# A change to a kernel

A Trainium2 kernel in raw Bass. Each change is traced through the code before it is run; then its result is given, and at the end why.

## The inputs

From the reference program:

~~~python
D_MODEL = 1024
BATCH = 1
SEQ = 1024
DEPTH = 1
N_META = 16
RMS_EPS = 1e-6
MASK_VALUE = -1e30
LB_FLOOR = 1e-30
S5_WIDTH = D_MODEL // 4
S5_GROUP_CH = 16
S5_GROUPS = S5_WIDTH // S5_GROUP_CH
S5_STATE = 64
S5_DT_MIN = 1e-3
S5_DT_MAX = 1e-1
HGRN_WIDTH = D_MODEL // 4
HGRN_HEADS = 4
HGRN_HEAD_DIM = HGRN_WIDTH // HGRN_HEADS
HGRN_CHUNK = 64
ATTN_WIDTH = D_MODEL // 2
ATTN_HEADS = 4
ATTN_V_DIM = ATTN_WIDTH // ATTN_HEADS
ATTN_QK_DIM = ATTN_V_DIM // 2
ATTN_BLOCK = 128
ROPE_THETA = 10000.0
MIX_WIDTH = S5_WIDTH + HGRN_WIDTH + ATTN_WIDTH
IN_SECTION_WIDTHS = (S5_WIDTH, HGRN_WIDTH, HGRN_WIDTH, HGRN_WIDTH, HGRN_WIDTH, ATTN_WIDTH, ATTN_WIDTH, ATTN_WIDTH)
IN_WIDTH = sum(IN_SECTION_WIDTHS)
MOE_GROUPS = 4
MOE_EXPERTS_PER_GROUP = 4
MOE_EXPERTS = MOE_GROUPS * MOE_EXPERTS_PER_GROUP
MOE_TOP_K = 2
MOE_FF = 512
kernel_name = 'hymba_s5_hgrn2_diffattn_hmoe'
~~~

The reference program's inputs, by name, type and shape:

~~~text
x: float32 [1, 1024, 1024]
meta_tokens: float32 [16, 1024]
norm_mix_g: float32 [1, 1024]
w_in: float32 [1, 1024, 2816]
s5_lambda_re: float32 [1, 16, 64]
s5_lambda_im: float32 [1, 16, 64]
s5_log_dt: float32 [1, 16]
s5_b_re: float32 [1, 16, 64, 16]
s5_b_im: float32 [1, 16, 64, 16]
s5_c_re: float32 [1, 16, 16, 64]
s5_c_im: float32 [1, 16, 16, 64]
s5_d: float32 [1, 256]
s5_w_glu: float32 [1, 256, 512]
hgrn_lower_bounds: float32 [1, 256]
hgrn_norm_g: float32 [1, 64]
diff_lambda_q1: float32 [1, 64]
diff_lambda_k1: float32 [1, 64]
diff_lambda_q2: float32 [1, 64]
diff_lambda_k2: float32 [1, 64]
diff_subln_g: float32 [1, 128]
w_out: float32 [1, 1024, 1024]
norm_ffn_g: float32 [1, 1024]
moe_w_group: float32 [1, 1024, 4]
moe_b_group: float32 [1, 4]
moe_w_expert: float32 [1, 1024, 16]
moe_b_expert: float32 [1, 16]
moe_w_gate: float32 [1, 16, 1024, 512]
moe_w_up: float32 [1, 16, 1024, 512]
moe_w_down: float32 [1, 16, 512, 1024]
final_norm_g: float32 [1024]
~~~

## The kernel

This version passes the check below. Parts that the changes do not touch are left out, as marked.

~~~python
from contextlib import ExitStack
import numpy as np
import concourse.bass as bass
from concourse import mybir
F32 = mybir.dt.float32
I32 = mybir.dt.int32
ACT = mybir.ActivationFunctionType
ALU = mybir.AluOpType
AX = mybir.AxisListType
P = 128
D = 1024
KD = D // P
META = 16
X = 1024
L = META + X
NT = X // P
EPS = 1e-6
S5_G, S5_C, S5_N = 16, 16, 64
S5_T = P // S5_C
S5_K = L // S5_T
S5_KM = META // S5_T
# ... lines 22 to 25 left out
SCALE = 64 ** -0.5
NG, NPG, NE, FF = 4, 4, 16, 512
SLOTS = X * 2
NB = (SLOTS + NE * (P - 1)) // P
LEAST = SLOTS // P
NB += NB % 2
C_ID, C_MASK, C_TRI, C_ONES, C_HM = 0, 128, 256, 384, 512
C_TOK, C_DESC4, C_J9, C_128J, C_SG, C_IOTAB = 896, 912, 916, 928, 936, 937
# ... lines 34 to 44 stand in the diff
    c[:, C_TRI:C_TRI + P] = i[:, None] < i[None, :]
    c[:, C_ONES:C_ONES + P] = 1.0
    s, t = (i % HC)[:, None], np.arange(HC)[None, :]
    for lv in range(HL):
# ... lines 49 to 53 left out
        c[:, C_HM + lv * HC:C_HM + (lv + 1) * HC] = m
    c[:, C_TOK:C_TOK + NT] = P * np.arange(NT)[None, :] + i[:, None]
    c[:, C_DESC4:C_DESC4 + 4] = [4, 3, 2, 1]
    c[:, C_J9:C_J9 + 9] = np.arange(9)
# ... lines 58 to 63 stand in the diff
    c[:, C_COS:C_COS + L] = np.concatenate([cos] * 4)
    c[:, C_SIN:C_SIN + L] = np.concatenate([-sin, sin, -sin, sin])
    return c
class Chain:
    def __init__(self, eng, sem):
        self.eng, self.sem, self.n = eng, sem, 0
# ... lines 70 to 73 left out
def build(nc, a, out, stage=99):
    ctx = ExitStack()
    with ctx:
        def sem(name):
            return ctx.enter_context(nc.semaphore(name))
        con = ctx.enter_context(nc.sbuf_tensor("con", [P, C_END], F32))
# ... lines 80 to 82 left out
        ps = ctx.enter_context(nc.psum_tensor("ps", [P, 8, 512], F32))
        def view(off, *shape):
            n = int(np.prod(shape))
            v = mem[:, off:off + n]
            if len(shape) == 2:
                v = v.rearrange("p (a b) -> p a b", a=shape[0])
            if len(shape) == 3:
# ... lines 90 to 95 stand in the diff
        oU = oHF + 2 * L
        oHQ = oU + 2 * L
        oAQ = oHQ + 2 * X
        oC = oAQ + 4 * X
        V = view(oV, 9, 1024)
        AK, HF, AQ, HQ = view(oAK, 4, L), view(oHF, 2, L), view(oAQ, 4, X), view(oHQ, 2, X)
        UP = view(oU, 2, S5_T, S5_K)
        XT = view(oC, KD, L)
        oW = oC + KD * L
        WR = [view(oW + i * 4096, KD, 512) for i in range(2)]
        oX = oW + 2 * 4096
        XN = view(oX, 3, 1024)
        JUNK = view(oX + 3072, 1024)
        SSQ, VAR, SD, RSTD = (sml[:, i * 9:i * 9 + 9] for i in range(4))
        params_loaded = sem("params_loaded")
        x_loaded = [sem(f"x_loaded{i}") for i in range(3)]
        w_loaded = [sem(f"w_loaded{i}") for i in range(6)]
        ssq_ready, var_ready, sd_ready, xn_ready = sem("ssq_ready"), sem("var_ready"), sem("sd_ready"), sem("xn_ready")
# ... lines 114 to 119 stand in the diff
        jobs = []
        for m in range(2):
            for c in range(3):
                jobs.append((0, "u", m, c))
        for m in range(2):
            for c in (1, 2):
                jobs.append((0, "hq", m, c))
        for m in range(2):
            for c in range(3):
                jobs.append((1, "hf", m, c))
        for t in range(9):
            jobs.append((2, "vl", 0, t))
        for t in range(9):
            jobs.append((3, "vr", 0, t))
        for m in range(4):
            for c in (1, 2):
                jobs.append((4, "aq", m, c))
        for m in range(4):
            for c in range(3):
                jobs.append((5, "ak", m, c))
        last_of = {j[0]: n + 1 for n, j in enumerate(jobs)}
        first_of = {}
# ... lines 142 to 147 stand in the diff
            return (0, META) if t == 0 else (META + P * (t - 1), META + P * t)
        ye_d = nc.dram_tensor("ye_d", (NB * P, D), F32, kind="Internal").ap()
# ... lines 150 to 169 stand in the diff
                sp.dma_start(WR[slot][:, :, 0:hi - lo],
                             a["w_in"].rearrange("(k p) n -> p k n", p=P)[:, :, lo:hi]).then_inc(w_loaded[s], 16)
                if s == 3:
                    sp_s5_up(sp)
                if s == 4:
                    sp_s5_toeplitz(sp)
        def act_project(act):
            for s in range(2):
                lo, hi, slot = SECT[s]
                act.dma_start(WR[slot][:, :, 0:hi - lo],
                              a["w_in"].rearrange("(k p) n -> p k n", p=P)[:, :, lo:hi]).then_inc(w_loaded[s], 16)
# ... lines 181 to 188 left out
            for n in range(len(jobs)):
# ... lines 190 to 192 left out
                if n + 1 == last_of[2]:
                    act.wait_ge(proj_evac, n + 1)
# ... lines 195 to 203 left out
        def dve_gain(dve, t):
            R = rows(t)
            lo, hi = cols(t)
            for j in range(2):
                dve.wait_ge(xt_ready, 2 * t + j + 1)
                nc.vector.tensor_tensor(XT[:, 4 * j:4 * j + 4, lo:hi],
                                        ps[:, 6 + j, 0:4 * R].rearrange("p (k t) -> p k t", k=4),
# ... lines 211 to 217 stand in the diff
                if t >= 1:
                    dve_gain(dve, t - 1)
            dve_s5_phasors(dve, link)
            dve_s5_maps(dve, link)
        def evacuate(act, n):
            s, kind, m, c = jobs[n]
# ... lines 224 to 230 left out
            if kind in ("vl", "vr"):
                R = rows(c)
                w = 256 if (kind == "vl" and c == 0) else 512
                o = 0 if kind == "vl" else 512
                ins = copy(V[0:R, c, o:o + w], b[0:R, 0:w])
            elif kind == "u":
                lo, hi = CH[c]
                ins = copy(UP[:, m, :, lo // S5_T:hi // S5_T], b[:, 0:hi - lo].rearrange("p (k s) -> p s k", s=S5_T))
            else:
                lo, hi = CH[c]
                dst = {"hq": HQ, "hf": HF, "ak": AK, "aq": AQ}[kind]
                sh = META if kind in ("hq", "aq") else 0
# ... lines 243 to 249 stand in the diff
                for j in range(2):
                    if t >= 1:
                        pe.wait_ge(xt_copied, 2 * t + j - 1)
                    for k in range(4):
# ... lines 254 to 257 left out
            for n, (s, kind, m, c) in enumerate(jobs):
                if first_of[s] == n:
                    pe.wait_ge(w_loaded[s], 16)
                if n >= 6:
                    pe.wait_ge(proj_evac, n - 5)
                W = WR[SECT[s][2]]
                for k in range(KD):
                    if kind in ("vl", "vr"):
                        R = rows(c)
                        lo, hi = cols(c)
                        w = 256 if (kind == "vl" and c == 0) else 512
                        mm = nc.tensor.matmul(ps[0:R, n % 6, 0:w], XT[:, k, lo:hi], W[:, k, 0:w], start=(k == 0), stop=(k == KD - 1))
                    else:
                        lo, hi = CH[c]
                        m0 = m + (2 if kind == "hq" else 0)
                        mm = nc.tensor.matmul(ps[:, n % 6, 0:hi - lo], W[:, k, m0 * P:(m0 + 1) * P], XT[:, k, lo:hi],
                                              start=(k == 0), stop=(k == KD - 1))
# ... lines 275 to 280 stand in the diff
        def take(*shape):
            nonlocal oS
            v = view(oS, *shape)
            oS += int(np.prod(shape))
            return v
        WIN = [take(S5_G, P), take(S5_G, P)]
        L1 = take(S5_G, S5_T + 1, S5_C)
        UC, UI, MJ, PR, PI, SPR, SPI = (take(S5_T + 1, S5_G) for _ in range(7))
        BB, BX = take(S5_G, S5_C), take(S5_G, S5_C)
# ... lines 290 to 296 stand in the diff
        GW = [view(oAQ + i * S5_G * P, S5_G, P) for i in range(2)]
        GA, GB = (v.rearrange("p g (s c) -> p g s c", s=S5_T) for v in GW)
        HS = TA[0:S5_C, 0:2048].rearrange("p (g n) -> p g n", g=S5_G)
        L2, U3 = (view(oW + i * 2048, S5_G, S5_T, S5_C) for i in range(2))
        oS = oC
        COS, SIN = take(S5_G, S5_K), take(S5_G, S5_K)
        T1, T2 = take(S5_G * S5_K), take(S5_G * S5_K)
        assert oS <= oW
        oS = oW + 4096
        US = take(S5_G, S5_K)
        WGLU = take(2, 512)
        assert oS <= oX
        XR = T1.rearrange("p (g k) -> p g k", g=S5_G)
        XS = T2.rearrange("p (g k) -> p g k", g=S5_G)
        YO = T1[:, 0:2048].rearrange("p (g k) -> p g k", g=S5_G)
# ... lines 312 to 314 left out
        MIX = [view(oU, 2, X), HQ, AQ]
        def mix(k):
            return MIX[0][:, k, :] if k < 2 else MIX[1][:, k - 2, :] if k < 4 else MIX[2][:, k - 4, :]
        up_d = nc.dram_tensor("up_d", (2 * P, S5_T, S5_K), F32, kind="Internal").ap()
        y_d = nc.dram_tensor("y_d", (2 * P, S5_T, P), F32, kind="Internal").ap()
# ... lines 320 to 322 left out
        to_zeroed, to_loaded, up_stored, us_loaded = sem("to_zeroed"), sem("to_loaded"), sem("up_stored"), sem("us_loaded")
        x_done, x_turned, w_ready = sem("x_done"), sem("x_turned"), sem("w_ready")
        y_done, y_copied, y_stored, y_loaded = sem("y_done"), sem("y_copied"), sem("y_stored"), sem("y_loaded")
        yu_ready, gelu_ready, glu_done, glu_gate, s5_done = sem("yu_ready"), sem("gelu_ready"), sem("glu_done"), sem("glu_gate"), sem("s5_done")
        late_loaded = sem("late_loaded")
        UNITS = [(g, min(g + 3, S5_G)) for g in range(0, S5_G, 3)]
        def sp_s5_up(sp):
            sp.wait_ge(proj_evac, 6)
            for m in range(2):
                sp.dma_start(up_d[m * P:(m + 1) * P], UP[:, m]).then_inc(up_stored, 16)
        def sp_s5_toeplitz(sp):
            sp.wait_ge(to_zeroed, 1)
            sp.wait_ge(prep_copied, 12)
            for s in range(S5_T):
                sp.dma_start(TO[S5_C * s:S5_C * (s + 1), :, S5_C * s:], HS[:, :, 0:P - S5_C * s]).then_inc(to_loaded, 16)
        def sp_s5(sp):
            sp.wait_ge(proj_done, NJ)
            sp.wait_ge(up_stored, 32)
            src = up_d.rearrange("(g c) s k -> s c g k", c=S5_C)
# ... lines 342 to 347 stand in the diff
                sp.dma_start(dst[t], YO[S5_C * t:S5_C * (t + 1)]).then_inc(y_stored, 16)
            sp.wait_ge(y_stored, 16 * S5_T)
# ... lines 350 to 356 stand in the diff
            act.wait_ge(phase_ready, 2)
            nc.scalar.activation(SN, SNI, ACT.Sin).then_inc(sin_ready, 1)
        def act_s5_prep(act, r):
# ... lines 360 to 366 left out
        def act_s5(act, link):
            for b in range(4):
                act.wait_ge(y_done, b + 1)
# ... lines 370 to 377 left out
        def dve_s5_phasors(dve, link):
            lr, li = par[:, P_S5:P_S5 + 16], par[:, P_S5 + 16:P_S5 + 32]
            sg = con[:, C_SG:C_SG + 1]
            tt, ts, stt = nc.vector.tensor_tensor, nc.vector.tensor_scalar, nc.vector.scalar_tensor_tensor
# ... lines 382 to 386 left out
            link(ts(kf, th, float(1 / (2 * np.pi)), MAGIC, ALU.mult, ALU.add))
            link(ts(kf, kf, -MAGIC, None, ALU.add))
            for part in (6.28125, 0.0019350051879882812, 3.0199157e-07):
                link(stt(th, kf, -part, th, ALU.mult, ALU.add))
# ... lines 391 to 412 left out
            def cmul(oc, os_, ac, as_, bc, bs, shape):
                n = int(np.prod(shape[1:]))
                pa, pb = TA[:, 0:n], TA[:, 1040:1040 + n]
                if len(shape) == 3:
                    pa, pb = (v.rearrange("p (a b) -> p a b", a=shape[1]) for v in (pa, pb))
# ... lines 418 to 423 left out
            for m in (1, 2, 4):
                sh = [P, m, S5_G]
# ... lines 426 to 447 left out
        def dve_s5_maps(dve, link):
            tt, ts = nc.vector.tensor_tensor, nc.vector.tensor_scalar
            sg, fr, sfi = con[:, C_SG:C_SG + 1], q[11], q[13]
            B1, B2, C1, C2 = (par[:, o:o + 256].rearrange("p (g c) -> p g c", g=S5_G) for o in (P_B1, P_B2, P_C1, P_C2))
            g2 = [P, S5_G, S5_C]
            ta, tb = (TA[:, o:o + 256].rearrange("p (g c) -> p g c", g=S5_G) for o in (0, 256))
# ... lines 454 to 458 left out
            def powers(tab, lo, n, rev=False):
                v = tab[:, lo:lo + n].rearrange("p s g -> p g s")
                if rev:
                    v = v[:, :, ::-1]
                return v.unsqueeze(3).to_broadcast([P, S5_G, n, S5_C])
            def rep(v, n):
                return v.unsqueeze(2).to_broadcast([P, S5_G, n, S5_C])
# ... lines 466 to 474 left out
            for lo, n in ((0, 8), (8, 1)):
                t3 = TB[:, 0:256 * n].rearrange("p (g s c) -> p g s c", g=S5_G, s=n)
                link(tt(t3, rep(C2, n), powers(PI, lo, n), ALU.mult))
                ins = stt_neg(L1[:, :, lo:lo + n], t3)
                if lo == 8:
# ... lines 480 to 489 stand in the diff
            link(nc.vector.memset(COS[:, :, 0], 1.0))
            link(nc.vector.memset(SIN[:, :, 0], 0.0))
            link(nc.vector.tensor_copy(COS[:, :, 1], UC[:, 8]))
            link(nc.vector.tensor_copy(SIN[:, :, 1], UI[:, 8]))
            for m in (1, 2, 4, 8, 16, 32, 64, 128):
                w = min(m, S5_K - 1 - m)
                sh = [P, S5_G, w]
                n = S5_G * w
                pa, pb = (T2[:, o:o + n].rearrange("p (g k) -> p g k", g=S5_G) for o in (0, 1040))
# ... lines 499 to 506 left out
            for n, (lo, hi) in enumerate(UNITS):
                b = 2 * (n % 4)
                w = (hi - lo) * S5_K
                dve.wait_ge(x_done, n + 1)
                link(tt(XR[:, lo:hi], ps[:, b, 0:w].rearrange("p (g k) -> p g k", k=S5_K), COS[:, lo:hi], ALU.mult))
                tt(XS[:, lo:hi], ps[:, b + 1, 0:w].rearrange("p (g k) -> p g k", k=S5_K), SIN[:, lo:hi], ALU.mult).then_inc(x_turned, 1)
                dve.wait_ge(x_turned, n + 1)
                link(tt(XR[:, lo:hi], XR[:, lo:hi], XS[:, lo:hi], ALU.add))
            for g in range(S5_G):
                ins = nc.vector.tensor_tensor_scan(XS[:, g], MJ[:, 8, g:g + 1].to_broadcast([P, S5_K]), XR[:, g], 0.0, ALU.mult, ALU.add)
            link(ins)
            tt(COS, COS, XS, ALU.mult).then_inc(w_ready, 1)
# ... lines 519 to 524 stand in the diff
                    dve.wait_ge(glu_done, 4 + 2 * m + h + 1)
                    dve.wait_ge(glu_gate, 2 * m + h + 1)
                    tt(mix(m).rearrange("p (k t) -> p t k", t=S5_T)[:, 4 * h:4 * h + 4],
                       ps[:, 4 + 2 * m + h, :].rearrange("p (t k) -> p t k", t=4),
# ... lines 529 to 542 left out
                    mm = nc.tensor.transpose(o, GW[r // 4][:, g], ident)
                else:
                    mm = nc.tensor.matmul(o[0:S5_C], BB[:, g], L1[:, g, 0:S5_T].rearrange("p t c -> p (t c)"), start=True, stop=True)
            mm.then_inc(prep_done, 1)
# ... lines 547 to 552 stand in the diff
                b = 2 * (n % 4)
                if n >= 4:
                    pe.wait_ge(x_turned, n - 3)
                for g in range(lo, hi):
                    for w in range(2):
                        mm = nc.tensor.matmul(ps[:, b + w, (g - lo) * S5_K:(g - lo + 1) * S5_K], WIN[w][:, g], US[:, g], start=True, stop=True)
# ... lines 559 to 562 left out
            for g in range(S5_G):
                o = ps[:, g // 4, (g % 4) * P:(g % 4 + 1) * P]
                nc.tensor.matmul(o, TO[:, g], US[:, g, S5_KM:], start=True, stop=False)
                nc.tensor.matmul(o, L1[:, g, 1:].rearrange("p t c -> p (t c)"), COS[:, g, S5_KM - 1:S5_K - 1], start=False, stop=False)
                mm = nc.tensor.matmul(o, L2[:, g].rearrange("p t c -> p (t c)"), SIN[:, g, S5_KM - 1:S5_K - 1], start=False, stop=True)
                if g % 4 == 3:
                    mm.then_inc(y_done, 1)
# ... lines 570 to 572 left out
            for n, m in enumerate((2, 3, 0, 1)):
# ... lines 574 to 579 left out
        CU, LF, KK = take(2, L), take(2, L), take(2, L)
        QE, KE = [take(HL, 512) for _ in range(2)], [take(HL, 512) for _ in range(2)]
        DE = take(3, 512)
        KT = take(9, P)
        SH = take(X // HC, P)
        TM = take(2, HL * HC)
        PB = take(2, HC)
        assert oS <= 48420
        QC, KP = view(oC + 2 * L, X), view(oC + 2 * L + L, L)
        RM = QE[0].rearrange("p a b -> p (a b)")[:, 0:L]
        OH = view(oHF, NT, 256)
# ... lines 591 to 594 left out
        gains_loaded = sem("gains_loaded")
# ... lines 596 to 604 left out
            sem(n) for n in ("sc_done", "sc_masked", "p_ready", "o_done", "o1_copied", "o_added"))
        osq_ready, oms_ready, osd_ready, oh_ready, ot_done, hgrn_done = (
            sem(n) for n in ("osq_ready", "oms_ready", "osd_ready", "oh_ready", "ot_done", "hgrn_done"))
        LN2_64 = float(64 * np.log(2.0))
# ... lines 609 to 616 stand in the diff
            link(nc.gpsimd.memset(RM[:, 0:1], 0.0))
            nc.gpsimd.memset(RM[:, META::HC], 0.0).then_inc(rm_ready, 1)
            for u in range(4):
                hp, half = u // 2, u % 2
# ... lines 621 to 623 left out
                for lv in range(HL):
                    pool.wait_ge(e_ready, 7 * u + (1 if lv == 0 else 2 + lv))
                    sl = 1 if lv == 0 else (lv + 1) % 3
                    nc.gpsimd.tensor_tensor(KE[u % 2][:, lv], KK[:, hp, META + c0:META + c0 + 512], DE[:, sl], ALU.mult).then_inc(ke_done, 1)
        def act_hgrn(act, link):
# ... lines 629 to 644 left out
            for hp in range(2):
# ... lines 646 to 648 left out
                f(QC, CU[:, hp, META:], ACT.Exp).then_inc(qdec_ready, 1)
                act.wait_ge(kd_ready, hp + 1)
                f(KP, KP, ACT.Exp).then_inc(kdec_ready, 1)
                f(DEC[:, 0:1], CU[:, hp, META - 1:META], ACT.Exp)
                f(DEC[:, 1:17], CU[:, hp, META + HC - 1::HC], ACT.Exp).then_inc(kdec_ready, 1)
                for b in range(3):
                    act.wait_ge(kt_turned, 3 * hp + b + 1)
                    if b == 0:
                        ins = nc.scalar.copy(KT[0:META, 0], ps[0:META, 4, 0:P])
# ... lines 658 to 669 left out
                for half in range(2):
                    u = 2 * hp + half
                    act.wait_ge(o_done, 8 * u + 8)
                    for r in range(2):
                        R = slice(64 * r, 64 * r + 64)
# ... lines 675 to 697 left out
        def dve_hgrn(dve, link):
            tt, ts, stt = nc.vector.tensor_tensor, nc.vector.tensor_scalar, nc.vector.scalar_tensor_tensor
            dve.wait_ge(zl_ready, 1)
            link(stt(LF, HF, 0.0, CU, ALU.min, ALU.subtract))
# ... lines 702 to 712 left out
            for m in range(2):
                link(stt(LF[:, m], LF[:, m], LFL[:, m:m + 1], CU[:, m], ALU.max, ALU.add))
# ... lines 715 to 719 left out
            for hp in range(2):
                if hp:
                    dve.wait_ge(qdec_ready, 2)
                for lo, n, w in ((0, 1, META), (META, 16, HC)):
                    cu = CU[:, hp, lo:lo + n * w].rearrange("p (n w) -> p n w", n=n)
                    ins = tt(KP[:, lo:lo + n * w].rearrange("p (n w) -> p n w", n=n),
# ... lines 726 to 736 left out
                for c in range(16):
# ... lines 738 to 740 left out
                    else:
                        ins = stt(SH[:, c], SH[:, c - 1], DEC[:, c:c + 1], uc, ALU.mult, ALU.add)
# ... lines 743 to 749 left out
            link(nc.vector.tensor_reduce(OMS, OSQ.rearrange("p t (h v) -> p (t h) v", h=4), AX.X, ALU.add))
# ... lines 751 to 753 left out
            dve.wait_ge(gains_loaded, 48)
# ... lines 755 to 758 left out
        def dve_levels(dve, u):
            tt = nc.vector.tensor_tensor
            hp, half = u // 2, u % 2
            lo = META + 512 * half
            def gaps(lv):
# ... lines 764 to 772 left out
                cu = CU[:, hp, lo:lo + 512].rearrange("p (n b) -> p n b", b=B)
# ... lines 774 to 781 left out
            def queries(lv):
                sl = 0 if lv == 0 else (lv + 1) % 3
                dve.wait_ge(e_ready, 7 * u + 2 + lv)
                tt(QE[u % 2][:, lv], HQ[:, hp, lo - META:lo - META + 512], DE[:, sl], ALU.mult).then_inc(qe_done, 1)
# ... lines 786 to 793 left out
        def dve_scores(dve, u):
            hm = con[:, C_HM:C_HM + HL * HC]
            hp, half = u // 2, u % 2
            for j in range(8):
# ... lines 798 to 803 left out
                nc.vector.tensor_reduce(PB[:, n % 2], TM[:, n % 2].rearrange("p (l t) -> p t l", l=HL), AX.X, ALU.add).then_inc(p_ready, 1)
# ... lines 805 to 813 left out
        def pe_hgrn(pe):
            pe.wait_ge(s5_done, 4)
            for hp in range(2):
# ... lines 817 to 820 left out
                mm = nc.tensor.transpose(ps[0:META, 4, 0:P], KP[:, 0:META], ident)
                mm.then_inc(kt_turned, 1)
                for t in range(8):
                    mm = nc.tensor.transpose(ps[:, 5 + t // 4, (t % 4) * P:(t % 4 + 1) * P], KP[:, META + P * t:META + P * (t + 1)], ident)
# ... lines 825 to 827 left out
                for c in range(16):
                    if c == 0:
                        rr, t = slice(0, META), 0
                    else:
                        rr, t = slice(64 * ((c - 1) % 2), 64 * ((c - 1) % 2) + 64), 1 + (c - 1) // 2
# ... lines 833 to 852 left out
        def scores(pe, u, j):
# ... lines 854 to 857 left out
            R = slice(64 * h, 64 * h + 64)
            for c in range(2):
                cc = slice(P * tl + 64 * c, P * tl + 64 * c + 64)
# ... lines 861 to 864 left out
        def outputs(pe, u, j):
# ... lines 866 to 869 left out
            R = slice(64 * h, 64 * h + 64)
# ... lines 871 to 874 left out
            for c in range(2):
                S = slice(64 * c, 64 * c + 64)
                mm = nc.tensor.matmul(ps[S, 6 + c, 256 * h + 64 * tl:256 * h + 64 * tl + 64], PB[S, n % 2],
# ... lines 878 to 884 stand in the diff
        WO = take(KD, 1024)
        OSQA = take(512)
        assert oS <= 48420
# ... lines 888 to 896 stand in the diff
        NJOB = 4 * NT
        def groups(i):
            x = list(range(i + 1))
# ... lines 900 to 905 left out
        def step_of(kind, n):
            return n + 1 if kind == "t" else n + 2 if kind == "o" else min(4 * n + 7, NJOB + 5)
# ... lines 908 to 913 left out
        for r, (kind, n, g) in enumerate(ring):
            if kind == "t":
                at_ready[n] = r + 1
        out_at = {n: r + 1 for r, (kind, n, g) in enumerate(ring) if kind == "o"}
        mix_at = {n: r + 1 for r, (kind, n, g) in enumerate(ring) if kind == "m"}
# ... lines 919 to 931 stand in the diff
            pool.wait_ge(half_ready, 1)
            pool.wait_ge(gains_loaded, 48)
            link(nc.gpsimd.tensor_scalar(GS8, GS8, 1.0 - LAM_INIT, None, ALU.mult))
# ... lines 935 to 940 left out
        def dve_lambda(dve, link):
            tt = nc.vector.tensor_tensor
            v = par[0:64, P_LAM:P_LAM + 4].rearrange("p (a b) -> p a b", b=2)
            tt(PRD[0:64], v[:, :, 0], v[:, :, 1], ALU.mult).then_inc(prd_ready, 1)
# ... lines 945 to 969 stand in the diff
                    dve_combine(dve, link, n - 1)
                if n < NJOB:
                    dve_maximum(dve, n, 1)
            dve_means(dve, link, NT - 1)
        def dve_maximum(dve, n, c):
# ... lines 975 to 977 left out
            nc.vector.tensor_reduce(NMX[:, 2 * (n % 2) + c:2 * (n % 2) + c + 1], logits(c)[:, 0:META + P * (n // 4 + 1)], AX.X, ALU.max,
                                    negate=True).then_inc(max_ready, 1)
        def dve_combine(dve, link, j):
            stt = nc.vector.scalar_tensor_tensor
            o = 2 * (j % 2)
            nk = META + P * (j // 4 + 1)
# ... lines 984 to 987 left out
            link(stt(RW[:, j % 2:j % 2 + 1], SUM[:, o:o + 1], NLAM, R1[:, o + 1:o + 2], ALU.mult, ALU.mult))
            A = PR_[j % 2]
            stt(A[:, 0, 0:nk], A[:, 1, 0:nk], RW[:, j % 2:j % 2 + 1], A[:, 0, 0:nk], ALU.mult, ALU.add).then_inc(a_ready, 1)
            if j % 4 == 1 and j >= 5:
                dve_means(dve, link, j // 4 - 1)
        def dve_means(dve, link, i):
# ... lines 994 to 996 left out
            link(nc.vector.tensor_reduce(ASS, OSQA.rearrange("p (h v) -> p h v", h=4), AX.X, ALU.add))
            nc.vector.tensor_scalar(ASS, ASS, 1.0 / P, EPS, ALU.mult, ALU.add).then_inc(ams_ready, 1)
        def act_attention(act, link):
            f = nc.scalar.activation
            act.wait_ge(lam_sum, 1)
            f(LAME, ps[:, 7, 0:2], ACT.Exp).then_inc(lame_ready, 1)
            r = 0
            for n in range(NJOB + 6):
                if n < NJOB:
                    nk = META + P * (n // 4 + 1)
# ... lines 1007 to 1017 left out
        def act_ring(act, link, r):
            kind, n, g = ring[r]
# ... lines 1020 to 1022 left out
            if kind == "t":
# ... lines 1024 to 1027 left out
                if "meta" in g:
                    ins = nc.scalar.copy(AT[n % 2][0:META, 8], b[0:META, P * len(x):P * len(x) + P])
                ins.then_inc(ring_free, 1)
            elif kind == "o":
# ... lines 1032 to 1038 left out
            else:
                nc.scalar.copy(AQ[:, :, P * n:P * n + P], b.rearrange("p (h q) -> p h q", h=4)).then_inc(ring_free, 1)
        def pe_attention(pe):
            pe.wait_ge(hgrn_done, 4)
            pe.wait_ge(prd_ready, 1)
            nc.tensor.matmul(ps[:, 7, 0:2], con[0:64, C_ONES:C_ONES + P], PRD[0:64], start=True, stop=True).then_inc(lam_sum, 1)
            pe.wait_ge(lame_ready, 1)
# ... lines 1046 to 1048 left out
                    pe_logits(pe, n)
                while r < len(ring) and step_of(*ring[r][:2]) <= n:
                    pe_ring(pe, r)
                    r += 1
# ... lines 1053 to 1060 stand in the diff
                    pe.wait_ge(exp_done, 2 * (n - 1) + c + 1)
                for k in range(0, nk, 512):
                    w = min(512, nk - k)
                    m = max(nk - P, k)
                    masked = m < k + w
                    mm = nc.tensor.matmul(logits(c)[:, k:k + w], AQ[R, h, P * i:P * i + P], AK[R, h, k:k + w], start=True, stop=not masked)
                    if masked:
                        mm = nc.tensor.matmul(logits(c)[:, m:k + w], ident, con[:, C_MASK + m - (nk - P):C_MASK + k + w - (nk - P)],
                                              start=False, stop=True)
                mm.then_inc(qk_done, 1)
        def pe_ring(pe, r):
            kind, n, g = ring[r]
# ... lines 1073 to 1075 left out
            if kind == "t":
                pe.wait_ge(a_ready, n + 1)
                A = PR_[n % 2][:, 0]
                for j, v in enumerate(g):
                    if v == "meta":
                        mm = nc.tensor.transpose(b[0:META, P * j:P * j + P], A[:, 0:META], ident)
                    else:
                        mm = nc.tensor.transpose(b[:, P * j:P * j + P], A[:, META + P * v:META + P * v + P], ident)
            elif kind == "o":
                i, h = n // 4, n % 4
                pe.wait_ge(ring_free, at_ready[n])
                vc = slice(512 + P * h, 512 + P * h + P)
                for k in range(i + 1):
                    nc.tensor.matmul(b[:, 0:P], AT[n % 2][:, k], V[:, 1 + k, vc], start=(k == 0), stop=False)
                mm = nc.tensor.matmul(b[:, 0:P], AT[n % 2][0:META, 8], V[0:META, 0, vc], start=False, stop=True)
# ... lines 1091 to 1095 left out
        H1 = view(oV, NT, D)
        XB, XN2 = view(oAK, 2, D), view(oAK + 2 * D, 2, D)
        XT2 = view(oAK + 4 * D, 2, KD, P)
        GF, WRT = view(oC + 22880, D), view(oC + 22880 + D, KD, 20)
        SS2, VA2, SD2, RS2 = (sml[:, 8 * i:8 * i + 8] for i in range(4))
        BR = sml[:, 430:450]
        xn_d = nc.dram_tensor("xn_d", (X, D), F32, kind="Internal").ap()
# ... lines 1103 to 1180 left out
        oS = oU
        LG = take(NT, 20)
        GM, GX, GS_, GP = take(NT), take(NT, 4), take(NT), take(NT)
        OHG, VAL, MX = take(NT, 4), take(NT, 4), take(NT)
        IG, M1, O1, M2, O2, E2 = take(NT, 4), take(NT), take(NT, 4), take(NT), take(NT, 4), take(NT)
        EXO = take(NT, 4, 4)
        OK1, OK2, OKS = take(NT, NE), take(NT, NE), take(NT, NE)
        RK, TOT, PRE = take(NT, NE), take(NT, NE), take(NT, NE)
        CNT, BLK, CB, BASE, BCMP, ECMP = take(NE), take(NE), take(NE), take(NE), take(NE, 8), take(NB, NE)
        SLF, EBF = take(2, NT), take(NB)
        NEW, OLD, RUN, PRV, BUF, NHALF, NPR = take(NB), take(NB), take(NB), take(NB), take(NB), take(1), take(1)
        PCMP = take(NB // 2)
        BLKF, REM, HOTR, HOTB = take(2, NT), take(2, NT), take(2 * NT, P), take(2 * NT, NB)
# ... lines 1194 to 1207 left out
        def pe_route(pe):
            pe.wait_ge(onehot_ready, 1)
            nc.tensor.matmul(IOTAP, con[:, C_ONES:C_ONES + P], con[:, C_TRI:C_TRI + P], start=True, stop=True)
            f = OKS.rearrange("p t e -> p (t e)")
            nc.tensor.matmul(ps[:, 0, 0:P], con[:, C_TRI:C_TRI + P], f, start=True, stop=True)
            nc.tensor.matmul(ps[:, 0, P:2 * P], con[:, C_ONES:C_ONES + P], f, start=True, stop=True).then_inc(rank_done, 1)
# ... lines 1214 to 1217 left out
        def dve_route(dve, link):
            tt, ts, stt, red = (nc.vector.tensor_tensor, nc.vector.tensor_scalar, nc.vector.scalar_tensor_tensor,
# ... lines 1220 to 1223 left out
            def first_of_max(oh, x, m):
                link(red(m, x, AX.X, ALU.max))
                link(tt(oh, x, b4(m), ALU.is_equal))
                link(tt(VAL, oh, con[:, C_DESC4:C_DESC4 + 4].unsqueeze(1).to_broadcast(s4), ALU.mult))
                link(red(MX, VAL, AX.X, ALU.max))
# ... lines 1229 to 1235 left out
            link(red(IG, EXO.rearrange("p t g e -> p t e g"), AX.X, ALU.add))
            first_of_max(O1, IG, M1)
            link(stt(IG, O1, -3.0e38, IG, ALU.mult, ALU.add))
# ... lines 1239 to 1245 left out
            link(red(GS_, GX, AX.X, ALU.add))
# ... lines 1247 to 1258 left out
            link(tt(BCMP, CNT.unsqueeze(2).to_broadcast([P, NE, 8]), con[:, C_128J:C_128J + 8].unsqueeze(1).to_broadcast([P, NE, 8]), ALU.is_gt))
            link(red(BLK, BCMP, AX.X, ALU.add))
            link(nc.vector.tensor_tensor_scan(CB, con[:, C_ONES:C_ONES + NE], BLK, 0.0, ALU.mult, ALU.add))
            link(tt(BASE, CB, BLK, ALU.subtract))
            link(ts(BASE, BASE, float(P), None, ALU.mult))
            link(tt(ECMP, CB.unsqueeze(1).to_broadcast([P, NB, NE]), con[:, C_IOTAB:C_IOTAB + NB].unsqueeze(2).to_broadcast([P, NB, NE]), ALU.is_le))
            link(red(EBF, ECMP, AX.X, ALU.add))
# ... lines 1266 to 1271 left out
            link(tt(PRV, NEW, con[:, C_IOTAB:C_IOTAB + NB], ALU.mult))
# ... lines 1273 to 1283 left out
            link(tt(PCMP, NHALF.to_broadcast([P, NB // 2]), con[:, C_IOTAB:C_IOTAB + NB // 2], ALU.is_gt))
            link(red(NPR, PCMP, AX.X, ALU.add))
# ... lines 1286 to 1288 left out
            for k, o in enumerate((OK1, OK2)):
                link(tt(o, o, RK, ALU.mult))
                link(red(SLF[:, k], o, AX.X, ALU.add))
# ... lines 1292 to 1295 left out
            link(stt(REM, BLKF, -float(P), SLF, ALU.mult, ALU.add))
# ... lines 1297 to 1299 left out
            link(tt(HOTB, fl[1].to_broadcast([P, n2, NB]), con[:, C_IOTAB:C_IOTAB + NB].unsqueeze(1).to_broadcast([P, n2, NB]), ALU.is_equal))
            for k in range(2):
                ins = tt(HOTB[:, NT * k:NT * k + NT], HOTB[:, NT * k:NT * k + NT], con[:, C_TOK:C_TOK + NT].unsqueeze(2).to_broadcast([P, NT, NB]), ALU.mult)
# ... lines 1303 to 1306 left out
        WGU = view(oC, 2 * 2 * KD, FF)
        WDN = view(oC + 2 * 2 * KD * FF, 2 * FF // P, D)
        oS = oAK
        XG, XGT, YE = take(2, D), take(2, KD, P), take(2, D)
        SG, HE, HET = take(2, FF), take(2, FF), take(2, FF // P, P)
        Y12 = [take(2, D) for _ in range(2)]
# ... lines 1313 to 1319 stand in the diff
        ix_seen = sem("ix_seen")
        ye_stored = [sem(f"ye_stored{i}") for i in range(2)]
        def blocks(eng, body):
# ... lines 1323 to 1333 left out
        def sp_experts(sp):
            sp.wait_ge(out_done, NT)
            sp.wait_ge(log_done, NT)
            sp.wait_ge(tables_ready, 1)
            def body(j, par, first, last):
                b = 2 * j + par
# ... lines 1340 to 1350 stand in the diff
                sp.dma_start(WDN[:, bass.ds(q * (FF // P), FF // P)], a["w_down"][bass.ds(e, 1)].rearrange("a (k p) n -> p (a k) n", p=P),
                             cond=new).then_inc(wdn_loaded, 16)
            return blocks(sp, body)
# ... lines 1354 to 1367 left out
        def pe_experts(pe):
# ... lines 1369 to 1371 left out
                    for k in range(4):
                        mm = nc.tensor.transpose(ps[:, 6 + h, P * k:P * k + P], XG[:, par, P * (4 * h + k):P * (4 * h + k) + P], ident)
                    mm.then_inc(xgt_ready, 1)
# ... lines 1375 to 1383 stand in the diff
            pe.wait_ge(slots_ready, 1)
            for s in (gu_done, ye_done):
                pe.sem_inc(s, 1)
# ... lines 1387 to 1390 left out
            def body(j, par, first, last):
# ... lines 1392 to 1406 left out
                pe.wait_ge(wdn_loaded, 16 * b + 16)
# ... lines 1408 to 1528 left out
        with nc.Block() as block:
            @block.sync
            def _(sp):
# ... lines 1532 to 1534 left out
            def _(act):
# ... lines 1536 to 1540 left out
            def _(dve):
# ... lines 1542 to 1546 left out
            def _(pe):
# ... lines 1548 to 1551 left out
            def _(pool):
# ... lines 1553 to 1556 left out
def layout(inputs):
    g = {k: np.asarray(v) for k, v in inputs.items()}
    par = np.zeros((P, P_END), np.float32)
    par[:, P_GMIX:P_GMIX + 8] = g["norm_mix_g"].reshape(8, P).T
    for j, name in enumerate(("s5_lambda_re", "s5_lambda_im")):
        par[:, P_S5 + 16 * j:P_S5 + 16 * j + 16] = np.concatenate([g[name][0].T] * 2)
# ... lines 1563 to 1565 left out
    for j, name in enumerate(("diff_lambda_q1", "diff_lambda_k1", "diff_lambda_q2", "diff_lambda_k2")):
# ... lines 1567 to 1569 left out
    par[:, P_B1:P_B1 + 256], par[:, P_B2:P_B2 + 256] = np.concatenate(b), np.concatenate(b[::-1])
    par[:, P_C1:P_C1 + 256], par[:, P_C2:P_C2 + 256] = np.concatenate(c), np.concatenate(c[::-1])
    router = np.concatenate([g["moe_w_group"][0], g["moe_w_expert"][0]], axis=1)
    return {
        "consts": constants(), "params": par, "x": g["x"][0], "meta_tokens": g["meta_tokens"],
# ... lines 1575 to 1577 left out
        "b_router": np.concatenate([g["moe_b_group"], g["moe_b_expert"]], axis=1),
        "w_gate": g["moe_w_gate"][0], "w_up": g["moe_w_up"][0], "w_down": g["moe_w_down"][0],
    }
def kernel(_stage=99, **inputs):
# ... lines 1582 to 1584 left out
    arrays = {f"in_{k}": np.ascontiguousarray(v) for k, v in layout(inputs).items()}
    a = {k[3:]: nc.dram_tensor(k, v.shape, mybir.dt.from_np(v.dtype), kind="ExternalInput").ap() for k, v in arrays.items()}
    out = nc.dram_tensor("out", (X, D), F32, kind="ExternalOutput").ap()
    build(nc, a, out, _stage)
    r = run_bass_kernel_spmd(nc, [arrays], core_ids=[0])
    return np.asarray(r.results[0]["out"]).reshape(1, X, D)
~~~

## The check

Each version is built for the chip and then run in the instruction-level simulator with its race detector on. The run must end, and the outputs must be finite and agree with the reference within bounds. A version can fail by a data race, a semaphore race, a deadlock, NaN or inf, wrong values, a read of memory that it has not written, or a refusal by the build. The simulator fills memory that was never written with NaN and refuses most reads of bytes that still belong to an earlier tile.

## Change 1, to the kernel above

~~~diff
--- before.py
+++ after.py
@@ -34,11 +34,12 @@
 C_COS = 976
 C_SIN = C_COS + L
 C_END = C_SIN + L
+C_SWAP = C_END
 P_GMIX, P_S5, P_D, P_LB, P_LAM = 0, 8, 56, 58, 60
 P_B1, P_B2, P_C1, P_C2 = 64, 64 + 256, 64 + 512, 64 + 768
 P_END = 64 + 1024
 def constants():
-    c = np.zeros((P, C_END), np.float32)
+    c = np.zeros((P, C_END + P), np.float32)
     i = np.arange(P)
     c[:, C_ID:C_ID + P] = np.eye(P)
     c[:, C_MASK:C_MASK + P] = np.where(i[None, :] <= i[:, None], 0.0, -1e30)
@@ -58,6 +59,7 @@
     c[:, C_128J:C_128J + 8] = 128 * np.arange(8)
     c[:, C_SG] = np.where(i < 64, -1.0, 1.0)
     c[:, C_IOTAB:C_IOTAB + NB] = np.arange(NB)
+    c[i ^ 32, C_SWAP + i] = 1.0
     inv = (np.float32(1.0) / (np.float32(10000.0) ** (np.arange(0, 64, 2, dtype=np.float32) / np.float32(64)))).astype(np.float32)
     ang = (np.arange(L, dtype=np.float32)[:, None] * inv[None, :]).astype(np.float32)
     cos, sin = np.cos(ang).T, np.sin(ang).T
@@ -90,6 +92,7 @@
                 v = v.rearrange("p (a b c) -> p a b c", a=shape[0], b=shape[1])
             return v
         ident = con[:, C_ID:C_ID + P]
+        SWAP = con[:, C_MASK:C_MASK + P]
         oV = 0
         oAK = oV + 9 * 1024
         oHF = oAK + 4 * L
@@ -114,6 +117,7 @@
         xt_ready, xt_copied = sem("xt_ready"), sem("xt_copied")
         proj_done, zero_ready = sem("proj_done"), sem("zero_ready")
         proj_evac = sem("proj_evac")
+        tables_loaded, swapped, roped, up_loaded = sem("tables_loaded"), sem("swapped"), sem("roped"), sem("up_loaded")
         dve_chain, act_chain, pool_chain = sem("dve_chain"), sem("act_chain"), sem("pool_chain")
         SECT = [(0, 512, 0), (512, 768, 1), (768, 1280, 0), (2304, 2816, 1), (1280, 1792, 0), (1792, 2304, 1)]
         CH = [(0, META), (META, META + 512), (META + 512, L)]
@@ -142,6 +146,8 @@
         for n, j in enumerate(jobs):
             first_of.setdefault(j[0], n)
         PREP = {12 + r: r for r in range(12)}
+        TURNS = [n for n, j in enumerate(jobs) if j[1] in ("aq", "ak")]
+        NTQ = sum(j[1] == "aq" for j in jobs)
         def rows(t):
             return META if t == 0 else P
         def cols(t):
@@ -150,20 +156,24 @@
         ye_zeroed, zero_tile = sem("ye_zeroed"), V[:, 1:3, 512:1024]
         ZEROED = NB - LEAST
         def pool_project(pool):
-            nc.gpsimd.memset(TO, 0.0).then_inc(to_zeroed, 1)
             nc.gpsimd.memset(zero_tile, 0.0).then_inc(zero_ready, 1)
             pool.wait_ge(zero_ready, 1)
             pool.wait_ge(xt_ready, 18)
             for b in range(NB - ZEROED, NB):
                 pool.dma_start(ye_d[P * b:P * b + P, :].rearrange("p (a n) -> p a n", a=2), zero_tile).then_inc(ye_zeroed, 16)
+            pool.wait_ge(up_stored, 32)
+            nc.gpsimd.memset(TO, 0.0).then_inc(to_zeroed, 1)
         def sp_project(sp):
             sp.dma_start(par[:, :], a["params"]).then_inc(params_loaded, 16)
-            sp.dma_start(con[:, 0:C_COS], a["consts"][:, 0:C_COS]).then_inc(params_loaded, 16)
+            for lo, hi in ((0, C_MASK), (C_TRI, C_COS)):
+                sp.dma_start(con[:, lo:hi], a["consts"][:, lo:hi]).then_inc(params_loaded, 16)
             for t in range(9):
                 if t >= 3:
                     sp.wait_ge(xt_ready, 2 * (t - 2))
                 src = a["meta_tokens"] if t == 0 else a["x"][P * (t - 1):P * t, :]
                 sp.dma_start(XN[0:rows(t), t % 3, :], src).then_inc(x_loaded[t % 3], 16)
+            sp.dma_start(con[:, C_COS:C_END], a["consts"][:, C_COS:C_END]).then_inc(tables_loaded, 16)
+            sp.dma_start(SWAP, a["consts"][:, C_SWAP:C_SWAP + P]).then_inc(tables_loaded, 16)
             for s in range(2, 6):
                 lo, hi, slot = SECT[s]
                 sp.wait_ge(proj_done, last_of[s - 2])
@@ -211,7 +221,7 @@
                                         par[:, P_GMIX + 4 * j:P_GMIX + 4 * j + 4].unsqueeze(2).to_broadcast([P, 4, R]),
                                         ALU.mult).then_inc(xt_copied, 1)
         def dve_project(dve, link):
-            dve.wait_ge(params_loaded, 32)
+            dve.wait_ge(params_loaded, 48)
             for t in range(10):
                 if t < 9:
                     dve_norm(dve, link, t)
@@ -243,7 +253,7 @@
                 ins = copy(dst[:, m, lo - sh:hi - sh], b[:, 0:hi - lo])
             ins.then_inc(proj_evac, 1)
         def pe_project(pe):
-            pe.wait_ge(params_loaded, 32)
+            pe.wait_ge(params_loaded, 48)
             for t in range(9):
                 R = rows(t)
                 pe.wait_ge(xn_ready, t + 1)
@@ -275,6 +285,34 @@
                 mm.then_inc(proj_done, 1)
                 if n in PREP:
                     pe_s5_prep(pe, PREP[n])
+                if n - 1 in TURNS:
+                    pe_turn(pe, TURNS.index(n - 1))
+            pe_turn(pe, len(TURNS) - 1)
+        def turned(r):
+            _, kind, m, c = jobs[TURNS[r]]
+            lo, hi = CH[c]
+            return (AQ[:, m, lo - META:hi - META] if kind == "aq" else AK[:, m, lo:hi]), slice(lo, hi)
+        def pe_turn(pe, r):
+            pe.wait_ge(proj_evac, TURNS[r] + 1)
+            if r >= 2:
+                pe.wait_ge(roped, r - 1)
+            x, _ = turned(r)
+            if r == 0:
+                pe.wait_ge(tables_loaded, 32)
+            nc.tensor.matmul(ps[:, 6 + r % 2, 0:x.shape[-1]], SWAP, x, start=True, stop=True).then_inc(swapped, 1)
+        def dve_rope(dve, link, r):
+            tt, stt = nc.vector.tensor_tensor, nc.vector.scalar_tensor_tensor
+            x, cols_ = turned(r)
+            b = ps[:, 6 + r % 2, 0:x.shape[-1]]
+            cos, sin = con[:, C_COS:C_COS + L][:, cols_], con[:, C_SIN:C_SIN + L][:, cols_]
+            dve.wait_ge(swapped, r + 1)
+            if r < NTQ:
+                link(stt(b, b, SCALE, sin, ALU.mult, ALU.mult))
+                link(stt(x, x, SCALE, cos, ALU.mult, ALU.mult))
+            else:
+                link(tt(b, b, sin, ALU.mult))
+                link(tt(x, x, cos, ALU.mult))
+            tt(x, x, b, ALU.add).then_inc(roped, 1)
         NJ = len(jobs)
         projected = [(proj_evac, NJ)]
         oS = oX
@@ -290,7 +328,7 @@
         q = [take(S5_G) for _ in range(14)]
         SNI, SN = take(2, S5_G), take(2, S5_G)
         assert oS <= 48420
-        TO = con[:, C_COS:C_COS + S5_G * P].rearrange("p (g n) -> p g n", g=S5_G)
+        TO = view(oU, S5_G, P)
         TA, TB = view(oAK, 2080), view(oAK + 2080, 2080)
         G3 = TA[:, 0:2048].rearrange("p (g s c) -> p g s c", g=S5_G, s=S5_T)
         H3 = TB[:, 0:2048].rearrange("p (g s c) -> p g s c", g=S5_G, s=S5_T)
@@ -342,6 +380,9 @@
             for s in range(S5_T):
                 sp.dma_start(US[S5_C * s:S5_C * (s + 1)], src[s]).then_inc(us_loaded, 16)
             sp.dma_start(WGLU, a["w_glu"].rearrange("(k p) n -> p k n", p=P)).then_inc(late_loaded, 16)
+            sp.wait_ge(y_done, 4)
+            for m in range(2):
+                sp.dma_start(UP[:, m], up_d[m * P:(m + 1) * P]).then_inc(up_loaded, 16)
             sp.wait_ge(y_copied, 4)
             dst = y_d.rearrange("(g c) t k -> t c g k", c=S5_C)
             for t in range(S5_T):
@@ -350,7 +391,7 @@
             for m in range(2):
                 sp.dma_start(YT[:, m], y_d[m * P:(m + 1) * P]).then_inc(y_loaded, 16)
         def act_s5_angles(act):
-            act.wait_ge(params_loaded, 32)
+            act.wait_ge(params_loaded, 48)
             nc.scalar.activation(q[0], par[:, P_S5 + 32:P_S5 + 48], ACT.Exp).then_inc(dt_ready, 1)
             act.wait_ge(phase_ready, 1)
             nc.scalar.activation(q[8], q[1], ACT.Exp).then_inc(mag_ready, 1)
@@ -480,10 +521,15 @@
                     ins.then_inc(l_ready, 1)
                 else:
                     link(ins)
+            dve.wait_ge(tables_loaded, 32)
+            for r in range(NTQ):
+                dve_rope(dve, link, r)
             dve.wait_ge(proj_done, last_of[4])
             link(tt(L2, rep(C1, 8), powers(SPI, 1, 8), ALU.mult))
             link(tt(U3, rep(C2, 8), powers(PR, 1, 8), ALU.mult))
             link(tt(L2, L2, U3, ALU.subtract))
+            for r in range(NTQ, len(TURNS)):
+                dve_rope(dve, link, r)
         def dve_s5(dve, link):
             tt, stt = nc.vector.tensor_tensor, nc.vector.scalar_tensor_tensor
             dve.wait_ge(proj_done, NJ)
@@ -519,6 +565,7 @@
             tt(SIN, SIN, XS, ALU.mult).then_inc(w_ready, 1)
             for m in range(2):
                 dve.wait_ge(y_loaded, 32)
+                dve.wait_ge(up_loaded, 32)
                 stt(YT[:, m], UP[:, m, :, S5_KM:], par[:, P_D + m:P_D + m + 1], YT[:, m], ALU.mult, ALU.add).then_inc(yu_ready, 1)
             for m in range(2):
                 for h in range(2):
@@ -547,6 +594,7 @@
         def pe_s5(pe):
             for s, v in projected:
                 pe.wait_ge(s, v)
+            pe.wait_ge(roped, len(TURNS))
             pe.wait_ge(us_loaded, 16 * S5_T)
             pe.wait_ge(prep_copied, 12)
             for n, (lo, hi) in enumerate(UNITS):
@@ -609,8 +657,8 @@
         def sp_hgrn(sp):
             sp.dma_start(GN, a["hgrn_norm_g"].to_broadcast([P, 64])).then_inc(gains_loaded, 16)
             sp.dma_start(GS, a["subln_g"].to_broadcast([P, P])).then_inc(gains_loaded, 16)
-            sp.wait_ge(y_done, 4)
-            sp.dma_start(con[:, C_COS:C_END], a["consts"][:, C_COS:C_END]).then_inc(gains_loaded, 16)
+            sp.wait_ge(swapped, len(TURNS))
+            sp.dma_start(con[:, C_MASK:C_MASK + P], a["consts"][:, C_MASK:C_MASK + P]).then_inc(gains_loaded, 16)
         def pool_hgrn(pool, link):
             pool.wait_ge(s5_done, 4)
             link(nc.gpsimd.memset(RM, 1.0))
@@ -878,7 +926,6 @@
                                       V[S, 1 + t, P * hp + 64 * h:P * hp + 64 * h + 64], start=True, stop=True)
             mm.then_inc(o_done, 1)
         oS = oC
-        ROT = [take(L + X) for _ in range(2)]
         PR_ = [take(2, L) for _ in range(2)]
         AT = [take(9, P) for _ in range(2)]
         OA = take(NT, 512)
@@ -888,9 +935,8 @@
         PRD, LAME, NLAM, GS8 = sml[:, 380:382], sml[:, 382:384], sml[:, 384:385], sml[:, 104:232]
         NMX, SUM, R0, R1, RW = (sml[:, 390 + 4 * i:394 + 4 * i] for i in range(5))
         ASS, HALF, ARS = sml[:, 412:416], sml[:, 416:420], sml[:, 420:424]
-        rot_loaded = [sem("rot_loaded0"), sem("rot_loaded1")]
-        roped, prd_ready, lam_sum, lame_ready, nlam_ready, half_ready = (
-            sem(n) for n in ("roped", "prd_ready", "lam_sum", "lame_ready", "nlam_ready", "half_ready"))
+        prd_ready, lam_sum, lame_ready, nlam_ready, half_ready = (
+            sem(n) for n in ("prd_ready", "lam_sum", "lame_ready", "nlam_ready", "half_ready"))
         qk_done, max_ready, exp_done, a_ready, ring_ready, ring_free = (
             sem(n) for n in ("qk_done", "max_ready", "exp_done", "a_ready", "ring_ready", "ring_free"))
         asq_ready, ams_ready, oa_ready = sem("asq_ready"), sem("ams_ready"), sem("oa_ready")
@@ -919,13 +965,6 @@
         def sp_attention(sp):
             sp.wait_ge(oh_ready, 1)
             sp.wait_ge(hgrn_done, 4)
-            for h in range(4):
-                if h >= 2:
-                    sp.wait_ge(roped, h - 1)
-                for b in range(4):
-                    d, s = slice(32 * b, 32 * b + 32), slice(32 * (b ^ 1), 32 * (b ^ 1) + 32)
-                    sp.dma_start(ROT[h % 2][d, 0:L], AK[s, h]).then_inc(rot_loaded[h % 2], 16)
-                    sp.dma_start(ROT[h % 2][d, L:], AQ[s, h]).then_inc(rot_loaded[h % 2], 16)
             sp.dma_start(WO, a["w_out"].rearrange("(k p) n -> p k n", p=P)).then_inc(late_loaded, 16)
         def pool_attention(pool, link):
             nc.gpsimd.memset(HALF, -0.5).then_inc(half_ready, 1)
@@ -945,25 +984,12 @@
             dve.wait_ge(lame_ready, 1)
             link(tt(NLAM, LAME[:, 1:2], LAME[:, 0:1], ALU.subtract))
             nc.vector.tensor_scalar(NLAM, NLAM, -LAM_INIT, None, ALU.add).then_inc(nlam_ready, 1)
-        def dve_rope(dve, link, h):
-            tt, stt = nc.vector.tensor_tensor, nc.vector.scalar_tensor_tensor
-            cos, sin = con[:, C_COS:C_COS + L], con[:, C_SIN:C_SIN + L]
-            dve.wait_ge(rot_loaded[h % 2], 128 * (h // 2 + 1))
-            rk, rq = ROT[h % 2][:, 0:L], ROT[h % 2][:, L:]
-            link(tt(rk, rk, sin, ALU.mult))
-            link(tt(AK[:, h], AK[:, h], cos, ALU.mult))
-            link(tt(AK[:, h], AK[:, h], rk, ALU.add))
-            link(stt(rq, rq, SCALE, sin[:, META:], ALU.mult, ALU.mult))
-            link(stt(AQ[:, h], AQ[:, h], SCALE, cos[:, META:], ALU.mult, ALU.mult))
-            tt(AQ[:, h], AQ[:, h], rq, ALU.add).then_inc(roped, 1)
         def logits(c):
             return ps[:, 3 * c:3 * c + 3, :].rearrange("p b n -> p (b n)")
         def dve_attention(dve, link):
             dve_lambda(dve, link)
             dve.wait_ge(nlam_ready, 1)
             for n in range(NJOB + 1):
-                if n < 4:
-                    dve_rope(dve, link, n)
                 if n < NJOB:
                     dve_maximum(dve, n, 0)
                 if n >= 1:
@@ -1053,8 +1079,9 @@
         def pe_logits(pe, n):
             i, h = n // 4, n % 4
             nk = META + P * (i + 1)
-            if n < 4:
-                pe.wait_ge(roped, n + 1)
+            if n == 0:
+                pe.wait_ge(roped, len(TURNS))
+                pe.wait_ge(gains_loaded, 48)
             for c in range(2):
                 R = slice(64 * c, 64 * c + 64)
                 if n >= 1:
@@ -1313,7 +1340,7 @@
         assert oS <= oC
         GFN = view(oC, D)
         OUTB = view(oC + D, 2, D)
-        wgu_loaded, wdn_loaded = sem("wgu_loaded"), sem("wdn_loaded")
+        w_loads, wdn_loaded = [sem("gate_loaded"), sem("up_w_loaded")], sem("wdn_loaded")
         ix_ready, xg_loaded = sem("ix_ready"), [sem(f"xg_loaded{i}") for i in range(2)]
         xgt_ready, xgt_copied, gu_done, sg_ready, he_ready, het_ready, het_copied, ye_done, ye_copied = (
             sem(n) for n in ("xgt_ready", "xgt_copied", "gu_done", "sg_ready", "he_ready", "het_ready", "het_copied", "ye_done", "ye_copied"))
@@ -1340,11 +1367,12 @@
                 e, q, new, free = (sp.value_load(tab[0:1, bass.ds(b, 1)], min_val=0, max_val=hi)
                                    for tab, hi in ((eblk, NE - 1), (ebuf, 1), (enew, 1), (efree, NB)))
                 if par or not first:
-                    sp.wait_ge(wgu_loaded, 32 * b)
+                    for i in range(2):
+                        sp.wait_ge(w_loads[i], 16 * b)
                 sp.wait_ge(gu_done, free)
                 for i, w in enumerate(("w_gate", "w_up")):
                     sp.dma_start(WGU[:, bass.ds(q * (2 * KD) + i * KD, KD)], a[w][bass.ds(e, 1)].rearrange("a (k p) n -> p (a k) n", p=P),
-                                 cond=new).then_inc(wgu_loaded, 16)
+                                 cond=new).then_inc(w_loads[i], 16)
                 if par or not first:
                     sp.wait_ge(wdn_loaded, 16 * b)
                 sp.wait_ge(ye_done, free)
@@ -1375,9 +1403,9 @@
             def buffer_of(b):
                 return pe.value_load(ebuf[0:1, bass.ds(b, 1)], min_val=0, max_val=1)
             def gate_up(b, par, q):
-                pe.wait_ge(wgu_loaded, 32 * b + 32)
                 pe.wait_ge(xgt_copied, 2 * b + 2)
                 for i in range(2):
+                    pe.wait_ge(w_loads[i], 16 * b + 16)
                     for k in range(KD):
                         mm = nc.tensor.matmul(ps[:, 2 * par + i, :], XGT[:, par, k], WGU[:, bass.ds(q * (2 * KD) + (i * KD + k), 1)], start=(k == 0), stop=(k == KD - 1))
                 mm.then_inc(gu_done, 1)
~~~

### Trace

1. Inventory in diff order.
- Constants: `consts` grows to `C_END + P` columns. `con` stays at `C_END`, and `SWAP` aliases `con[:, C_MASK:...]`.
- New semaphores: `tables_loaded`, `swapped`, `up_loaded`; `roped` is only declared earlier. New `TURNS`, `NTQ`.
- Pool zeroes `TO` after `up_stored` 32. `TO` moves from `con` to `view(oU, ...)`, over `UP`.
- SP loads the constants in two pieces (params waits 32 become 48), then the tables and SWAP.
- PE gains `pe_turn` (banks 6/7), and DVE gains a chunked `dve_rope` during the projections.
- `UP` is reloaded from `up_d`, and DVE waits on `up_loaded`. `pe_s5` waits on `roped`.
- `sp_hgrn` loads the mask instead of the tables.
- `ROT` goes, so attention buffers move down by 4128 columns. `pe_logits` waits change.
- `wgu_loaded` splits into two semaphores.

2. Numbers. L = 1040, oAK = 9216, oHF = 13376, oU = 15456, oHQ = 17536, oAQ = 19584, oC = 23680, oW = 32000, oX = 40192. S5_K = 130. Jobs: u 0-5, hq 6-9, hf 10-15, vl 16-24, vr 25-33, aq 34-41, ak 42-53. So NJ = 54, `TURNS` = 34..53 (20 entries) and NTQ = 8.

3. Constants. Is every column loaded before its read? The pieces are 0:128 and 256:976 on `params_loaded`, with params itself: three times 16 = 48, matching the three printed waits. 976:C_END and 128:256 come under `tables_loaded`, 32 in all. The DRAM array comes from the numpy shape, so `C_SWAP:C_SWAP + P` is in bounds.

4. SWAP's contents. `c[i ^ 32, C_SWAP + i] = 1.0`, and a matmul gives lhsT.T @ rhs, so out[i] = x[i^32]. The removed code moved rows `32 * (b ^ 1)` into block b, the same permutation. The sign is already in the SIN table (-sin, sin, -sin, sin).

5. `TO` on top of `UP`. `TO` is 2048 columns, `UP` 2080. Could the memset hit live `UP`? Evacuations 0-5 give proj_evac 6; `sp_s5_up` waits for it and stores two halves, `up_stored` 32; Pool waits 32, then memsets. Each is a completion. The Toeplitz DMAs wait `to_zeroed`. The PE wait on `to_loaded` is not printed, but its count is unchanged (8 times 16). No overlap is left here.

6. Does moving the memset create a cycle? Pool needs xt_ready 18 and `up_stored`. SP issues the latter at s = 3, after proj_done last_of[1] = 16 and proj_evac 6. At s = 4 SP waits `to_zeroed` and `prep_copied` 12; preps sit at jobs 12-23, before the first turn at n = 35. Then s = 5 waits proj_done 34 and loads weights for job 42. Nothing in that path waits on a rope, so it advances.

7. `UP` reload. SP waits `y_done` 4, whose last increment rides on the last SIN matmul, after every `TO` read; matmuls complete in program order by the Trainium skill's TensorE page. Two DMAs raise `up_loaded` to 32, and DVE waits 32 before `stt(YT..., UP...)`. `us_loaded` and the reload only read `up_d`. SP then waits `y_copied`, which ACT raises from `y_done`: no loop. `mix(0)` is written by DVE later, after the `UP` reads.

8. `pe_turn` by hand. n = 35: r = 0, waits proj_evac 35 and tables 32, writes bank 6. n = 36: r = 1, bank 7. n = 37: r = 2 waits roped 1, so rope 0 has finished with bank 6. n = 42: r = 7, waits proj_evac 42 and roped 6. The last, r = 19 after the loop, waits proj_evac 54 and roped 18. Projection banks are n % 6 = 0..5. Widths are 16 or 512, within one bank.

9. Are banks 6/7 still in use by preps? The prep bank lines are left out. Any ACT prep copies precede evacuation 34 in ACT's queue if prep 11 is copied by then; ACT is FIFO, and `act.wait_ge(proj_evac, n + 1)` at n = 24 holds ACT on its own completions. The unprinted placement of the copies leaves a small doubt.

10. DVE order versus PE. DVE reaches rope 0 after the L1 maps, whose `l_ready` increment comes first. PE waits at turn 2 for `roped` 1, the end of rope 0. Ropes 0-7 need swapped 1..8, the eighth issued after job 42's matmuls. Then `dve.wait_ge(proj_done, last_of[4])` = 42 is already met. L2/U3 occupy WR[0], free after section 4. Ropes 8-19 need AK evacuations; `l_ready` precedes all ropes, and `to_loaded` depends on SP alone. No wait by ACT on something later is printed. No cycle.

11. Rope operands. `stt(b, b, SCALE, sin)`: one PSUM tensor input, fp32 PSUM output. `tt(x, x, b)`: one PSUM input. Both are legal on VectorE. `link` separates the three, and the unlinked last one raises `roped`; the next rope touches another chunk and bank. DVE overwrites x only after `swapped` shows that PE has read it. PE read x after proj_evac, so ACT's write is ordered as well.

12. Indices: AQ chunk `lo - META:hi - META` pairs with table columns lo:hi, as the old `sin[:, META:]` did. AQ gets SCALE on both terms; AK does not. Chunks c = 1, 2 cover 1024 columns and c = 0, 1, 2 cover 1040.

13. Scratch: GW fills AQ exactly and TA/TB fill AK. Both precede the evacuations into them; `dve_s5` uses T2 as scratch, and L2 uses par and SPI. Roped AK/AQ survive until attention.

14. `pe_s5` writes banks 6/7 at unit 3. `pe.wait_ge(roped, len(TURNS))` puts those after DVE's last PSUM read.

15. The mask. `sp_hgrn` waits swapped 20, so SWAP's last read is done. `gains_loaded` totals 48, and `pe_logits` at n = 0 now waits 48 before the mask matmul.

16. Shifted attention buffers. PR_ oC+0..4160, AT ..6464, OA ..10560, WO ..18752, OSQA ..19264. HGRN held QE at 6240..12384 and KE at ..18528, so WO's load lands on them. `sp.wait_ge(hgrn_done, 4)` and `oh_ready` still precede it. PR_ lands on CU, but ACT's exps follow PE logits, and PE waits hgrn_done 4. GF at oC+22880 is fixed and clear of the new WO and OSQA; its load is not printed. Expert weights wait `out_done`.

17. Split weights. SP waits `16 * b` on each before reissuing, so one DMA per semaphore is in flight. PE waits `16 * b + 16` before each half. At b = 0 that is 16, at b = 1 it is 32. The increments match the old 32 per block.

18. Weighing. No printed line yields a fault. The riskiest new access is `TO` sharing bytes with `UP`, closed by `pool.wait_ge(up_stored, 32)` before and `sp.wait_ge(y_done, 4)` with `dve.wait_ge(up_loaded, 32)` after. Next is bank 6/7 reuse, closed by the `roped` waits, with the unseen prep lines the remaining doubt. The forecast is a pass.

Verdict before the run: it passes the check (chance of passing: 87 in 100).

### Result

The version passed the check.

## Why change 1 passed

A near version failed with a data race:

~~~text
PsumBankConflict: PSUM bank conflict (core 0): PE WRITE(ps) and the earlier DVE READ(ps) both use PSUM bank 6, partitions 0-31, and nothing orders them: the earlier instruction is DVE instruction #197 and engine PE is only synchronized with DVE instructions through #194.
Prior Instruction I-2290 : DVE TensorTensor wait:S[dve_chain]>=137 out=[dt.float32@mem_set+12352:[[48420, 128], [1, 512]]] in=[dt.float32@mem_set+12352:[[48420, 128], [1, 512]], dt.float32@ps_set+3072:[[4096, 128], [1, 512]]] op=AluOpType.add  update:S[roped]++1
[cut]
~~~

From that version to this one:

~~~diff
--- before.py
+++ after.py
@@ -595,4 +595,5 @@
             for s, v in projected:
                 pe.wait_ge(s, v)
+            pe.wait_ge(roped, len(TURNS))
             pe.wait_ge(us_loaded, 16 * S5_T)
             pe.wait_ge(prep_copied, 12)
~~~

A place that one missing line breaks is the reuse of PSUM banks 6 and 7. `pe_turn` writes `ps[:, 6 + r % 2, ...]` and `dve_rope` reads it. In `pe_s5`, unit n = 3 has `b = 2 * (n % 4)` = 6 and writes both banks, and `if n >= 4` gives that unit no `x_turned` wait.

The near version lacked `pe.wait_ge(roped, len(TURNS))` in `pe_s5`. Its message fits that line. `mem_set+12352` is 9216 + 3 × 1040 + 16, so AK chunk m = 3, c = 1: job 52, r = 18, bank 6 (`ps_set+3072`). PE's last earlier wait on DVE ropes is in `pe_turn` at r = 19, for `roped` 18, which covers r = 17. Three instructions a rope put that at #194 and r = 18's add at #197, as printed. The PE write is likely unit 3 of `pe_s5`; that part is cut.

With the line, PE waits for `roped` 20, the last add of r = 19, so both banks are drained first. The rule, that two engines' accesses to one bank and quadrant must be ordered, is in the message; the Trainium skill's PSUM page gives it for the chip, where neither version was run. Before this change rope used SBUF `ROT` only, so these reads of banks 6 and 7 did not exist.

The trace in hindsight. Step 14 decided it: it names unit 3, banks 6/7 and the `roped` wait, the pair and line that the near run exposes. Step 8 supplies the `roped` 18 bound behind #194. One clause is false: step 10 says that `to_loaded` depends on SP alone, but `sp_s5_toeplitz` first waits for Pool's `to_zeroed` and for `prep_copied`, as step 6 itself says. Neither waits on a rope, so step 10's finding of no cycle stands. Step 18 ranked `TO` over `UP` as riskiest and put the bank reuse second; the near run shows that the latter breaks without its wait, and no run shown tests the former.

Step 5 left the PE wait on `to_loaded` to unprinted lines, step 9 rested on the unseen placement of prep copies, and step 13 gave "Both precede the evacuations into them" without a closing line. The result settles these for the simulated run only; it shows no race there.

To carry over. When a change puts a PE-to-DVE hand-off into spare PSUM banks, find the next phase's first write to those banks and check that it waits for the last DVE read, since a ring wait such as `roped` r - 1 leaves the final two turns uncovered.
